# A change to a kernel

A Trainium2 kernel in Tile. Each change is traced through the code before it is run; then its result is given, and at the end why.

## The inputs

From the reference program:

~~~python
D_MODEL = 1024
BATCH = 1
SEQ = 1024
DEPTH = 1
CHUNK = 64
Q_BLOCK = 128
HEAD_DIM_A = 64
N_HEADS_A = D_MODEL // (2 * HEAD_DIM_A)
ATTN_WIDTH = N_HEADS_A * 2 * HEAD_DIM_A
ROPE_THETA = 10000.0
POOL_WINDOWS = (2, 4, 8, 16)
POOL_GROUPS = len(POOL_WINDOWS)
POOL_WIDTH = D_MODEL // 2
POOL_GROUP_DIM = POOL_WIDTH // POOL_GROUPS
N_BRANCHES = 2
IN_WIDTH = 3 * ATTN_WIDTH + POOL_WIDTH + N_BRANCHES * D_MODEL
SPLIT_POINTS = (ATTN_WIDTH, 2 * ATTN_WIDTH, 3 * ATTN_WIDTH, 3 * ATTN_WIDTH + POOL_WIDTH)
N_GROUPS = 4
EXPERTS_PER_GROUP = 8
N_EXPERTS = N_GROUPS * EXPERTS_PER_GROUP
TOP_K = 2
EXPERT_FF = D_MODEL // 2
MOE_BLOCK = 256
LN_EPS = 1e-5
RMS_EPS = 1e-5
ALPHA = (2.0 * DEPTH) ** 0.25
BETA = (8.0 * DEPTH) ** -0.25
NEG_INF = -1e30
kernel_name = 'hybrid_diffattn_pool_hmoe_deepnorm'
_first_inputs = setup_inputs
_narrow_inputs = setup_inputs
~~~

The reference program's inputs, by name, type and shape:

~~~text
x: float32 [1, 1024, 1024]
positions: int32 [1, 1024]
w_in: float32 [1, 1024, 5632]
gate_bias: float32 [1, 2048]
lam_vecs: float32 [1, 4, 64]
subln_gain: float32 [1, 128]
w_pool: float32 [1, 4, 128, 128]
pool_scale: float32 [1, 512]
w_branch_a: float32 [1, 1024, 1024]
w_branch_b: float32 [1, 512, 1024]
w_out: float32 [1, 1024, 1024]
ln1_gain: float32 [1, 1024]
ln1_bias: float32 [1, 1024]
w_router_group: float32 [1, 1024, 4]
b_router_group: float32 [1, 4]
w_router_expert: float32 [1, 1024, 32]
b_router_expert: float32 [1, 32]
w_gate_up: float32 [1, 32, 1024, 1024]
w_down: float32 [1, 32, 512, 1024]
ln2_gain: float32 [1, 1024]
ln2_bias: float32 [1, 1024]
~~~

## The kernel

This version passes the check below. Parts that the changes do not touch are left out, as marked.

~~~python
import math
from collections import deque
from contextlib import ExitStack
from functools import partial
import numpy as np
import concourse.bass as bass
import concourse.tile as tile
from concourse import mybir
F32 = mybir.dt.float32
F32R = mybir.dt.float32r
BF = mybir.dt.bfloat16
I32 = mybir.dt.int32
AF = mybir.ActivationFunctionType
OP = mybir.AluOpType
AX = mybir.AxisListType
IO = bass.IndirectOffsetOnAxis
DRAM = bass.MemoryType.DRAM
PSUM = bass.MemoryType.PSUM
T = 1024
D = 1024
NH = 8
NE = 32
CAP = 96
NBLK = -(-T // CAP)
ROWS = NBLK * CAP
MAXB = 2 * T // CAP
ALPHA = 2.0 ** 0.25
LAMBDA_INIT = 0.8 - 0.6 * math.exp(-0.3 * 0)
EPS = 1e-5
MAGIC = 1.5 * 2.0 ** 23
NEG = -1e30
BIG = 1e30
RS_BITS, RS_C, RS_K = float(0x5F1FFFF9), 2.38924456, 1 / 0.703952253
PE_N = 0.4167
LN2 = math.log(2.0)
W_BUFS = 5
NS = 15
NS2 = 9
NM = 3
M_AT = (13, 16, 17)
PRE = 5
MOE_ENG = ()
WH_BUFS = 5
XT_BUFS = 1
HT_BUFS = 1
Y_BUFS = 2
NXG = 4
COUNT_AT = 1
ROPE_POOL = (1,)
SQ_HI = 1
SQ_LO = 1
MEAN_LAG = 1
B = tuple(2300.0 + 550.0 * i for i in range(8))
FR = (0.5, 0.25, 0.25)
S5_LATE = ((32, "turn", 6),)
S5 = {
    1: (),
    2: ((13, "turn", 0), (15, "route", 0)),
    3: ((1, "turn", 1), (3, "route", 1), (8, "places", 0), (11, "turn", 2), (13, "place", 0), (13, "route", 2), (14, "places", 1)),
    4: ((2, "place", 1), (4, "places", 2), (10, "turn", 3), (10, "place", 2), (12, "route", 3)),
    5: ((3, "places", 3), (10, "turn", 4), (10, "place", 3), (12, "route", 4)),
    7: ((3, "places", 4), (10, "turn", 5), (10, "place", 4), (12, "route", 5), (21, "places", 5), (26, "place", 5)) + S5_LATE,
}
S5_END = (("logits", 6), ("route", 6), ("turn", 7), ("weights", 6), ("logits", 7), ("route", 7), ("places", 6), ("weights", 7), ("place", 6), ("places", 7), ("place", 7))
Y_OUT = (6, 7)
COMB = ()
M4 = 4
LN2_ORDER = tuple(range(8))
DVE_STATS = (0, 4)
LN2_LAST = 7
C_ID = 0
C_IOTA, C_FREQ, C_RCNT, C_P, C_DOWN, C_PAY, C_N = 128, 224, 225, 241, 242, 250, 314
P_GB, P_SUB, P_PS, P_N = 0, 16, 17, 21
def constants():
# ... lines 75 to 78 left out
    c[:, C_FREQ] = np.tile(freq, 4)
# ... lines 80 to 86 left out
def table():
    t = np.zeros((NE, NBLK, CAP, 4), np.float32)
    t[..., 0] = 4 * T
    t[..., 1] = T + np.arange(NE)[:, None, None] // 8 * CAP + np.arange(CAP)
    return t.reshape(NE * ROWS, 4)
def body(tc, ctx, A, out):
    nc = tc.nc
    PE, ACT, DVE, POOL, SP = nc.tensor, nc.scalar, nc.vector, nc.gpsimd, nc.sync
    cp = ctx.enter_context(tc.tile_pool(name="cp", bufs=1))
    S = ctx.enter_context(tc.tile_pool(name="S", bufs=NS))
    smp = tc.tile_pool(name="sm", bufs=1)
    sm = smp.__enter__()
    dr = ctx.enter_context(tc.tile_pool(name="dr", bufs=1, space=DRAM))
    uid = [0]
    ph3 = tc.tile_pool(name="ph3", reuse_waits="tile", bufs=1)
    ph = {"ph3": ph3.__enter__()}
    def nm(s):
        uid[0] += 1
        return f"{s}{uid[0]}"
    def slot(shape, dt, name):
        return S.tile([128] + shape, dt, name=nm(name), tag="S", bufs=NS)
    def slot2(shape, dt, name):
        return ph["S2"].tile([128] + shape, dt, name=nm(name), tag="S2", bufs=NS2)
    def raw4(shape, name="raw", dt=F32):
        return sm.tile([128] + shape, dt, name=nm(name), tag="raw4", bufs=2)
    def st(shape, name="st", dt=F32):
        return sm.tile([128] + shape, dt, name=nm(name), tag="st", bufs=8)
    def os_(shape, name="os", dt=F32):
        return ph["ph3"].tile([128] + shape, dt, name=nm(name), tag="os" if len(shape) < 2 else "os2", bufs=6 if len(shape) < 2 else 1)
    def tiny(shape, name, dt=F32, bufs=2):
        return (ph["S2"] if "S2" in ph else sm).tile([128] + shape, dt, name=nm(name), tag="t_" + name, bufs=bufs)
    def r(ap):
        return ap.bitcast(F32)
    def split(hi, lo, src):
        ACT.copy(hi, src)
        DVE.tensor_sub(lo, src, r(hi))
    def rsqrt_steps(y, x, q):
        return [
            lambda: (ACT.activation(y, x.bitcast(I32), AF.Exp, scale=-0.5 * LN2 / 2 ** 23, bias=rs_b),
                     ACT.activation(q, y, AF.Square)),
            lambda: (DVE.tensor_mul(x, x, q), DVE.scalar_tensor_tensor(q, x, -4.2, x, op0=OP.add, op1=OP.mult)),
            lambda: (DVE.scalar_tensor_tensor(q, q, 7.0, x, op0=OP.add, op1=OP.mult),
                     DVE.scalar_tensor_tensor(y, q, -7.0, y, op0=OP.add, op1=OP.mult)),
        ]
    def mm3(ps, a, b, start, stop):
        PE.matmul(ps, a[0], b[0], start=start, stop=False)
        PE.matmul(ps, a[0], b[1], start=False, stop=False)
        PE.matmul(ps, a[1], b[0], start=False, stop=stop)
    cst = cp.tile([128, C_N], F32, name="cst")
    par = cp.tile([128, P_N], F32, name="par")
    ident = cst[:, C_ID:C_ID + 128]
    eps = cp.tile([128, 1], F32, name="eps")
    DVE.memset(eps, EPS)
    rs_b = cp.tile([128, 1], F32, name="rs_b")
    DVE.memset(rs_b, 0.5 * LN2 * (127 - 0.0430))
    gain8 = cp.tile([128, 1], F32, name="gain8")
    neglam = cp.tile([128, 1], F32, name="neglam")
    RQ = [dr.tile([4, 32, 6, T], F32, name=f"RQ{p}") for p in range(4)]
    RK = [dr.tile([4, 32, 4, T], F32, name=f"RK{p}") for p in range(4)]
    RV = [dr.tile([2, T, 256], F32, name=f"RV{p}") for p in range(4)]
    OT = [dr.tile([128, 2, T], F32, name=f"OT{h}") for h in range(6)]
    Z = [dr.tile([128, T], F32, name=f"Z{m}") for m in range(8)]
    G0 = [dr.tile([128, T], F32, name=f"G0{m}") for m in range(8)]
    X1 = dr.tile([T, D], F32, name="X1")
    Y = dr.tile([T + 4 * CAP, D], F32, name="Y")
    TAB = dr.tile([NE * ROWS, 4], F32, name="TAB")
    order = A["order"]
    where = {k: i for i, k in enumerate(order)}
    n_half = 2 * where["wo", 0] + W_BUFS
    raws, halves = {}, {}
    state = {"conv": 0, "fill": 0.0}
    def w_load(i):
        if i < len(order) and i not in raws:
            raws[i] = raw4([1024], "wraw")
            SP.dma_start(raws[i], A["w1"][i])
    def w_ahead(n):
        while state["conv"] < min(n, n_half):
            j = state["conv"]
            w_load(j // 2)
            t = sm.tile([128, 2, 512], F32R, name=nm("w"), tag="w", bufs=W_BUFS)
            split(t[:, 0], t[:, 1], raws[j // 2][:, 512 * (j % 2):512 * (j % 2) + 512])
            halves[j] = t
            state["conv"] = j + 1
            if j % 2:
                w_load(j // 2 + 1)
                w_load(j // 2 + 2)
    def wt(key, j):
        i = 2 * where[key] + j
        w_ahead(i + 1)
        return halves[i].rearrange("p h (a b) -> p h a b", a=2 if key[0] == "v" else 4)
    def w_done(key, j):
        i = 2 * where[key] + j
        halves.pop(i)
        w_ahead(i + 1 + W_BUFS)
    xT = []
    ps1 = tc.tile_pool(name="ps1", reuse_waits="tile", bufs=8, space=PSUM)
    p1 = ps1.__enter__()
    pu = [[p1.tile([128, 512], F32, name=f"pu{m}{h}", tag="u", bufs=8) for h in range(2)] for m in range(4)]
    tabs = slot([2, T], F32, "tabs")
    tt = slot([2, T], F32, "tt")
    pf = slot([2, T], F32, "pf")
    for k in range(8):
        xr = raw4([T], "xr")
        SP.dma_start(xr, A["xT"][k])
        ur = st([512], "ur")
        SP.dma_start(ur, A["wu"][k])
        xt = slot([2, T], F32R, "xT")
        split(xt[:, 0], xt[:, 1], xr)
        xT.append(xt)
        uh, ul = st([512], "uh", F32R), st([512], "ul", F32R)
        split(uh, ul, ur)
        for m in range(4):
            for h in range(2):
                c, t = slice(m * 128, m * 128 + 128), slice(h * 512, h * 512 + 512)
                mm3(pu[m][h], (uh[:, c], ul[:, c]), (xt[:, 0, t], xt[:, 1, t]), k == 0, k == 7)
        if k == 1:
            lam_v = st([256], "lam_v")
            ACT.dma_start(cst, A["cst"])
            ACT.dma_start(par, A["par"])
            ACT.dma_start(lam_v, bass.AP(tensor=A["lam"].tensor, offset=0, ap=[[0, 128], [1, 256]]))
            ACT.dma_start(pf[:, 1].bitcast(I32), bass.AP(tensor=A["pos"].tensor, offset=0, ap=[[0, 128], [1, T]]))
            DVE.tensor_scalar(gain8, par[:, P_SUB:P_SUB + 1], (1.0 - LAMBDA_INIT) * -5.0 / 16, None, op0=OP.mult)
    w_ahead(W_BUFS)
    uT = [slot([2, T], F32, "uT") for _ in range(2)]
    for m in range(4):
        for h in range(2):
            ACT.copy(uT[m // 2][:, m % 2, h * 512:h * 512 + 512], pu[m][h])
    ps1.__exit__(None, None, None)
    DVE.tensor_copy(pf[:, 0], pf[:, 1].bitcast(I32))
    ang, n = pf[:, 0], pf[:, 1]
    DVE.tensor_scalar(ang, pf[:, 0], cst[:, C_FREQ:C_FREQ + 1], None, op0=OP.mult)
# ... lines 218 to 220 left out
    PI = 3.1415925
    for j, shift in ((1, 0.0), (0, 0.25)):
        rr = tt[:, j]
        DVE.tensor_scalar(n, ang, 1.0 / (2 * math.pi), shift, op0=OP.mult, op1=OP.add)
        DVE.tensor_scalar(n, n, MAGIC, MAGIC, op0=OP.add, op1=OP.subtract)
# ... lines 226 to 228 left out
        if shift:
            DVE.tensor_scalar(rr, rr, math.pi / 2, PI, op0=OP.add, op1=OP.min)
            DVE.tensor_scalar(rr, rr, -PI, None, op0=OP.max)
        else:
            DVE.tensor_scalar(rr, rr, PI, -PI, op0=OP.min, op1=OP.max)
        ACT.activation(tabs[:, j], rr, AF.Sin)
# ... lines 235 to 241 left out
    DVE.tensor_scalar(neglam, neglam, LAMBDA_INIT, None, op0=OP.subtract)
    cosT, sinT = tabs[:, 0], tabs[:, 1]
    cur = {"f": 0}
    def F(shape, name="f"):
        n = cur["f"] = cur["f"] + 1
        settle(("f", n - cur["nF"]))
        return cur["F"].tile([128] + shape, F32, name=nm(name), tag="F", bufs=cur["nF"])
    post = deque()
    def later(f, *tags):
        post.append((f, tags))
    soon = deque()
    def tick(n=1):
        while n > 0 and (post or soon):
            if soon:
                soon.popleft()()
            else:
                post.popleft()[0]()
            n -= 1
    def settle(tag=None):
        while any(tag is None or tag in x[1] for x in post):
            tick()
    def g_v(p):
        w = [wt(("v", p, j // 2), j % 2) for j in range(4)]
        for tp in range(4):
            ps = F([2, 256], "pv")
            for s in range(2):
                t = slice((2 * tp + s) * 128, (2 * tp + s) * 128 + 128)
                for k in range(8):
                    ww = w[k // 2]
                    mm3(ps[:, s], (xT[k][:, 0, t], xT[k][:, 1, t]), (ww[:, 0, k % 2], ww[:, 1, k % 2]), k == 0, k == 7)
                    if tp == 3 and s and k % 2:
                        w_done(("v", p, k // 4), k // 2 % 2)
                    if k % 4 == 3:
                        yield 12 * 256 * PE_N
            def done(ps=ps, tp=tp):
                hi, lo = st([2, 256], "vh", F32R), st([2, 256], "vl", F32R)
                split(hi, lo, ps)
                for j, x in enumerate((hi, lo)):
                    SP.dma_start(RV[p][j, tp * 256:tp * 256 + 256].rearrange("(s q) c -> q s c", s=2), r(x))
            later(done, ("f", cur["f"]), ("v", p))
    def rows(ps, key, h, act, last):
        t = slice(h * 512, h * 512 + 512)
        for k in range(8):
            w = wt(key, k // 4)
            mm3(ps, (w[:, 0, k % 4], w[:, 1, k % 4]), (act[k][:, 0, t], act[k][:, 1, t]), k == 0, k == 7)
            if last and k % 4 == 3:
                w_done(key, k // 4)
            if k % 2:
                yield 6 * 512 * PE_N
    def g_qk(p, which):
        R, q = (RQ[p], True) if which == "q" else (RK[p], False)
        for h in range(2):
            t = slice(h * 512, h * 512 + 512)
# ... lines 295 to 297 left out
            fa = ("f", cur["f"])
            yield from rows(pA, ("qk", p, which, 0), h, xT, h)
            def mulA(j, tab, pA=pA, o=o):
                o[j] = st([512], "o")
                DVE.tensor_mul(o[j], pA, tab)
# ... lines 303 to 307 left out
            def mulB(j, tab, pB=pB, o=o):
                x = st([512], "x")
                DVE.tensor_mul(x, pB, tab)
                e = POOL if j in ROPE_POOL and p else DVE
                (e.tensor_add if j else e.tensor_sub)(o[j], o[j], x)
            def out(j, o=o, t=t):
                hi, lo = st([512], "rh", F32R), st([512], "rl", F32R)
                if q:
                    ACT.activation(hi, o[j], AF.Copy, scale=0.125)
                    DVE.scalar_tensor_tensor(lo, o[j], 0.125, r(hi), op0=OP.mult, op1=OP.subtract)
                else:
                    split(hi, lo, o[j])
                for b, x in ((j, hi), (2 + j, lo)) + (((4 + j, hi),) if q else ()):
                    SP.dma_start(R[:, :, b, t].rearrange("j r t -> (j r) t"), r(x))
# ... lines 322 to 371 left out
            def done(ps=ps, t=t):
                o = st([512], "go")
                ACT.activation(o, ps, AF.Identity, bias=par[:, P_GB + m:P_GB + m + 1])
                SP.dma_start(G0[m][:, t], o)
# ... lines 376 to 389 left out
    def run(*gens):
        for g in gens:
            for _ in g:
                tick()
    def load_k(h, m):
        Kt[h, m] = ph["ph3"].tile([128, T], F32R, name=nm("K"), tag="K", bufs=3)
        POOL.dma_start(Kt[h, m], RK[h // 2][2 * (h % 2) + m].rearrange("r b t -> (r b) t"))
    def load_q(h, half):
        Qt[h, half] = slot([2, 2, 512], F32R, "Q")
        b = RQ[h // 2]
        for m in range(2):
            for o in range(2):
                POOL.dma_start(Qt[h, half][:, o, m], b[2 * (h % 2) + m, :, 2 * o:2 * o + 4, half * 512:half * 512 + 512])
    def load_v(h):
        Vt[h] = slot([2, 8, 128], F32R, "V")
        for j in range(2):
            POOL.dma_start(Vt[h][:, j], RV[h // 2][j].rearrange("(k q) c -> q k c", q=128)[:, :, (h % 2) * 128:(h % 2) * 128 + 128])
    Kt, Qt, Vt, oT = {}, {}, {}, {}
    pooled, mixed, sig = [], [], {}
    ps2 = tc.tile_pool(name="ps2", reuse_waits="tile", bufs=8, space=PSUM)
    cur.update(F=ps2.__enter__(), nF=8)
    gp = g_pool()
    for i, _ in enumerate(g_v(0)):
# ... lines 413 to 431 left out
    tri = cp.tile([128, 128], BF, name="tri")
    one = cp.tile([128, 128], BF, name="one")
    cum = cp.tile([128, NE], BF, name="cum")
    first = cp.tile([128, 2, NE], F32, name="first")[:CAP]
    spare = cp.tile([128, 4, 8], F32, name="spare")[:CAP]
    POOL.iota(spare, pattern=[[CAP, 4], [0, 8]], base=T + 1, channel_multiplier=1, allow_small_or_imprecise_dtypes=True)
    DVE.memset(first, 0.0)
    entry = cp.tile([128, 8, 2], I32, name="entry")
# ... lines 440 to 442 left out
    mean_w = cp.tile([128, 128], F32R, name="mean_w")
# ... lines 444 to 446 left out
    ps3 = tc.tile_pool(name="ps3", reuse_waits="tile", bufs=1, space=PSUM)
    p3 = ps3.__enter__()
    cur.update(F=p3, nF=2)
    fq = []
    def fill(ns):
        state["fill"] += ns
        while state["fill"] > 0 and fq:
            try:
                state["fill"] -= next(fq[0])
                tick()
            except StopIteration:
                fq.pop(0)
        if not fq:
            tick(2)
    done = set()
    def tracked(key, g):
        yield from g
        done.add(key)
    def need(key):
        while key not in done:
            fill(500.0)
        settle(key)
        state["fill"] = min(state["fill"], 0.0)
    Pt, stat = {}, {}
    def score(h, i, m):
        W = 128 * (i + 1)
        if m == 0:
            Pt[h, i] = [ph["ph3"].tile([128, T], F32, name=nm("P"), tag="P", bufs=5) for _ in range(2)]
# ... lines 475 to 478 left out
        ps = p3.tile([128, T], F32, name=nm("ps"), tag="S", bufs=2)
# ... lines 480 to 486 left out
    def weigh(h, i):
        W = 128 * (i + 1)
        p, st_ = Pt[h, i], stat[h, i]
        DVE.reciprocal(st_[:, 2:4], st_[:, 2:4])
        DVE.tensor_mul(st_[:, 3:4], st_[:, 3:4], neglam)
        ACT.activation(p[1][:, :W], p[1][:, :W], AF.Copy, scale=st_[:, 3:4])
        if i in COMB:
            ACT.activation(p[0][:, :W], p[0][:, :W], AF.Copy, scale=st_[:, 2:3])
    def combine(h, i):
        W = 128 * (i + 1)
        p, st_ = Pt[h, i], stat.pop((h, i))
        if i in COMB:
            POOL.tensor_add(p[0][:, :W], p[0][:, :W], p[1][:, :W])
            return
        DVE.scalar_tensor_tensor(p[0][:, :W], p[0][:, :W], st_[:, 2:3], p[1][:, :W], op0=OP.mult, op1=OP.add)
    aT = {}
    def transp(h, i, g):
# ... lines 504 to 512 left out
        ps = p3.tile([128, 4, 128], F32, name=nm("tp"), tag="T", bufs=1)
# ... lines 514 to 518 left out
    def av(h, pr):
        while soon:
            tick()
        o = p3.tile([128, 2, 256], F32, name=nm("po"), tag="O", bufs=1)
        n = 2 * pr + 2
        parts = [(0, 0, 0)] + [(n - 1, a, b) for a, b in ((0, 0), (0, 1), (1, 0))] + [(0, 0, 1), (0, 1, 0)]
# ... lines 525 to 531 left out
        def halves_():
            if SQ_HI == 0:
                POOL.tensor_copy(sq[:, 0], q)
            elif SQ_HI == 1:
                ACT.activation(sq[:, 0], o[:, 0], AF.Square)
            else:
                DVE.tensor_copy(sq[:, 0], q)
            (DVE if SQ_LO else POOL).tensor_sub(sq[:, 1], q, r(sq[:, 0]))
        def mean():
            for j in range(2):
                PE.matmul(o[:, 1], mean_w, sq[:, j], start=j == 0, stop=j == 1)
            ACT.activation(x, o[:, 1], AF.Identity, bias=eps)
        def done():
            of = os_([256], "of")
            DVE.scalar_tensor_tensor(of, o[:, 0], gain8, y, op0=OP.mult, op1=OP.mult)
            if h >= 6:
                if pr == 0:
                    oT[h] = slot([2, T], F32R, "oT")
                split(oT[h][:, 0, t], oT[h][:, 1, t], of)
            else:
                hl = [os_([256], "ohl", F32R) for _ in range(2)]
                split(hl[0], hl[1], of)
                for j in range(2):
                    SP.dma_start(OT[h][:, j, t], r(hl[j]))
# ... lines 556 to 607 left out
    s2 = tc.tile_pool(name="S2", reuse_waits="tile", bufs=1)
    ph["S2"] = s2.__enter__()
    mg = {}
    def load_gz(m):
        g, z = slot2([T], F32, "g"), slot2([T], F32, "gz")
        SP.dma_start(g, G0[m])
        SP.dma_start(z, Z[m])
        ACT.activation(g, g, AF.Sigmoid)
        return g, z
    def merged(m, q):
        b = 4 if q < 3 else 2
        if m % b == 0:
            mg[m // b, q] = (slot if q < 3 else slot2)([b, 2, 256], F32R, "mg")
        return mg[m // b, q][:, m % b]
# ... lines 622 to 625 left out
    for m in range(8):
        if m < 7:
            gz[m + 1] = load_gz(m + 1)
        if m == M4:
            ps3.__exit__(None, None, None)
            ps4 = tc.tile_pool(name="ps4", reuse_waits="tile", bufs=8, space=PSUM)
            cur.update(F=ps4.__enter__(), nF=8)
        for h in range(2):
            t = slice(h * 512, h * 512 + 512)
            if m % 3 == 0 or m >= M4:
                ps = F([512], "pa")
            else:
                if h == 0:
                    pa = p3.tile([128, T], F32, name=nm("pa"), tag="S", bufs=2)
                ps = pa[:, t]
            for _ in rows(ps, ("wa", m), h, oT, h):
                pass
            x = st([512], "mt")
            DVE.tensor_mul(x, ps, gz[m][0][:, t])
            DVE.tensor_add(x, x, gz[m][1][:, t])
            for q in range(2):
                d = merged(m, 2 * h + q)
                split(d[:, 0], d[:, 1], x[:, 256 * q:256 * q + 256])
    ps4.__exit__(None, None, None)
    w_ahead(n_half)
    wo = {}
    whole = {}
    for i in range(4, 8):
        whole[i] = slot([2, D], F32R, "wo")
        if i % 2 == 0:
            raw = slot([2, 1024], F32, "wraw")
        raws[where["wo", i]] = raw[:, i % 2]
        SP.dma_start(raw[:, i % 2], A["w1"][where["wo", i]])
    for i in range(8):
        b = where["wo", i]
        for h in range(2):
            k, n = i // 4 * 4 + i % 2 * 2 + h, i // 2 % 2
            c = slice(h * 512, h * 512 + 512)
            if i > 3:
                wo[k, n] = whole[i][:, 0, c], whole[i][:, 1, c]
                split(*wo[k, n], raws[b][:, c])
            elif 2 * b + h in halves:
                wo[k, n] = halves[2 * b + h][:, 0], halves[2 * b + h][:, 1]
            else:
                w_load(b)
                wo[k, n] = st([512], "wo", F32R), st([512], "wo", F32R)
                split(*wo[k, n], raws[b][:, c])
    lnp = [slot2([D], F32, "lnp") for _ in range(2)]
    for j in range(2):
        SP.dma_start(lnp[j], bass.AP(tensor=A["ln"].tensor, offset=j * D, ap=[[0, 128], [1, D]]))
    ps5 = tc.tile_pool(name="ps5", reuse_waits="tile", bufs=1, space=PSUM)
# ... lines 677 to 690 left out
    wr = ph["S2"].tile([128, 8, 36], F32, name="wr")
    br = ph["S2"].tile([128, 36], F32, name="br")
# ... lines 693 to 696 left out
    def turned(x):
        xT1 = raw4([8, 128], "xT1")
        for g in range(2):
            px = p5.tile([128, 4, 128], F32, name=nm("px"), tag="X", bufs=2)
            for k in range(4):
                PE.transpose(px[:, k], x[:, (4 * g + k) * 128:(4 * g + k) * 128 + 128], ident)
            ACT.copy(xT1[:, 4 * g:4 * g + 4], px)
        return xT1
    def logits(xT1):
        pr = p5.tile([128, 512], F32, name=nm("pr"), tag="R", bufs=2)
        for k in range(8):
            PE.matmul(pr[:, :36], xT1[:, k], wr[:, k], start=k == 0, stop=k == 7)
        lg = tiny([36], "lg")
        DVE.tensor_add(lg, pr[:, :36], br)
        return lg, pr
    def route(j, lg, pr):
# ... lines 713 to 717 left out
        ACT.activation(eg, lg[:, 0:4], AF.Exp, bias=ngm, accum_out=sg)
        le, to = lg[:, 4:36].rearrange("p (g e) -> p g e", g=4), lambda v: v[:, :, None].to_broadcast([128, 4, 8])
        mx, f, oh, t = tiny([2, 4], "mx"), tiny([2, 4], "f"), tiny([2, 4, 8], "oh"), tiny([2, 4, 8], "t", bufs=1)
        tg, fg = tiny([4], "tg"), tiny([1], "fg")
# ... lines 722 to 737 left out
        M = tiny([2, NE], "M")
# ... lines 739 to 743 left out
    def weights(j, s, mx, G, eg):
        gm, ngm, sg, me, gp, m1, m2, nm1, e2, w = (s[:, i:i + 1] for i in range(10))
        eq = tiny([2, 4], "eq", bufs=1)
        for k, m in enumerate((m1, m2)):
            DVE.scalar_tensor_tensor(eq[:, k], mx[:, k], 1.0, G, op0=OP.mult, op1=OP.mult, accum_out=m)
        DVE.tensor_reduce(me, eg, AX.X, OP.max)
# ... lines 750 to 753 left out
        DVE.tensor_scalar(w, e2, 1.0, None, op0=OP.add)
# ... lines 755 to 757 left out
    def places(j, M, Ms, pr):
        pp = pr[:, 256:288]
        PE.matmul(pp, tri, Ms, start=True, stop=False)
        PE.matmul(pp, one, cum, start=False, stop=True)
        oh = st([2, CAP + 2 * NE], "ohr")
        at = tiny([2], "at")
# ... lines 764 to 766 left out
        for k in range(2):
            t = tiny([NE], "pt", bufs=1)
            DVE.scalar_tensor_tensor(t, M[:, k], 1.0, pp, op0=OP.mult, op1=OP.mult, accum_out=at[:, k:k + 1])
        for k in range(2):
# ... lines 771 to 773 left out
    def place(j, M, pr, oh, at):
        pf = pr[:CAP, 384:448]
        for k in range(2):
            PE.matmul(pf, oh[:, k, :CAP], oh[:, k, CAP:], start=k == 0, stop=k == 1)
        DVE.tensor_add(first, first, pf.rearrange("p (c e) -> p c e", c=2))
        sf = tiny([2], "sf")
        for k in range(2):
            t = tiny([NE], "pt", bufs=1)
            DVE.scalar_tensor_tensor(t, M[:, k], float(ROWS), cst[:, C_IOTA:C_IOTA + NE], op0=OP.mult, op1=OP.mult,
                                     accum_out=sf[:, k:k + 1])
        DVE.tensor_add(entry[:, j], sf, at)
    def store_rows(j):
        for k in range(2):
            q = POOL.indirect_dma_start(out=TAB, out_offset=IO(ap=entry[:, j, k:k + 1], axis=0), in_=pay[:, j, k], in_offset=None,
                                        bounds_check=NE * ROWS - 1, oob_is_err=False)
            for o in scat:
                tc.declare_no_dep(q.ins, o.ins, reason="other rows of the table")
            scat.append(q)
    tl = [{} for _ in range(8)]
    def begin(j):
        xx = tl[j]["x"] = slot2([D], F32, "xx")
        POOL.dma_start(xx, A["x"][j * 128:j * 128 + 128])
        tl[j]["w"] = [p5.tile([128, 512], F32, name=nm("pw"), tag="W", bufs=4) for _ in range(2)]
        tl[j]["s"] = tiny([12], "bs")
    def mix(j, k, n):
        t = slice((j % 2) * 128, (j % 2) * 128 + 128)
        b = 4 if j < 6 else 2
        d = mg[k // b, j // 2][:, k % b]
        mm3(tl[j]["w"][n], (d[:, 0, t], d[:, 1, t]), wo[k, n], k == 0, k == 7)
    def residual(j, n):
        c, x = slice(n * 512, n * 512 + 512), tl[j]["x"]
        DVE.scalar_tensor_tensor(x[:, c], x[:, c], ALPHA, tl[j]["w"][n], op0=OP.mult, op1=OP.add)
        DVE.bn_stats(tl[j]["s"][:, 6 * n:6 * n + 6], x[:, c])
    def norm(j):
        x = tl[j]["x"]
        layer_norm(tiny, x, tl[j]["s"], x, *lnp)
        POOL.dma_start(X1[j * 128:j * 128 + 128], x)
    def step(what, j):
        if what == "turn":
            x = tl[j]["x"]
            tl[j]["t"] = turned(x)
            y = slot2([D], F32, "yy") if j in Y_OUT else x
            POOL.tensor_scalar(y, x, ALPHA, None, op0=OP.mult)
            POOL.dma_start(Y[j * 128:j * 128 + 128], y)
# ... lines 818 to 827 left out
        elif what == "places":
            tl[j]["p"] = places(j, *tl[j]["m"][:3])
        else:
            place(j, *tl[j]["p"])
            if j < 6:
                store_rows(j)
    with tc.manual_schedule(engines={mybir.EngineType.PE, mybir.EngineType.Activation}):
        for group in ((0, 1), (2,), (3,), (4,), (5,), (6, 7)):
            for j in group:
                begin(j)
            todo = list(S5[group[-1]])
            i = 0
            for n in range(2):
                for j in group:
                    for k in range(8):
                        while todo and todo[0][0] <= i:
                            step(*todo.pop(0)[1:])
                        mix(j, k, n)
                        i += 1
                    if i == 32:
                        for s_ in todo:
                            step(*s_[1:])
                    residual(j, n)
# ... lines 851 to 857 left out
    mo = ctx.enter_context(tc.tile_pool(name="mo", reuse_waits="tile", bufs=1))
    p6p = tc.tile_pool(name="ps6", reuse_waits="tile", bufs=1, space=PSUM)
    p6 = p6p.__enter__()
    def mt(shape, name, dt, bufs):
        return mo.tile([128] + shape, dt, name=nm(name), tag=name, bufs=bufs)
    def rt(shape, name, dt, bufs):
        return mt(shape, name, dt, bufs)[:CAP]
    def pt(shape, name, bufs, rows=128):
        return p6.tile([128] + shape, F32, name=nm(name), tag=name, bufs=bufs)[:rows]
    def extra(shape, name, dt=F32):
        return mo.tile([128] + shape, dt, name=nm(name), tag="M", bufs=NM)
    idx = rt([3, NE], "idx", I32, 1)
    tok, wgt = first[:, 0], first[:, 1]
    def rows_at(c, pad):
        no = rt([NE], "no", F32, 3)
        if isinstance(pad, bass.AP) and pad.shape[1] == NE:
            DVE.scalar_tensor_tensor(no, tok, 0.0, pad, op0=OP.is_equal, op1=OP.mult)
        else:
            DVE.tensor_scalar(no, tok, 0.0, pad, op0=OP.is_equal, op1=OP.mult)
        DVE.scalar_tensor_tensor(idx[:, c], tok, -1.0, no, op0=OP.add, op1=OP.add)
    rows_at(2, pay[:CAP, 0, 0, 3:4])
    xgs = [rt([D], f"xg{i}", F32, 1) for i in range(NXG)]
    def turn_to(n, name):
        return mt([2, n, CAP], name, F32R, {8: XT_BUFS, 4: HT_BUFS}[n])
    def transposed(src, n, name, t=None):
        t = t or turn_to(n, name)
        for g in range(0, n, 4):
            p = pt([4, CAP], "X", 3)
            for k in range(4):
                PE.transpose(p[:, k], src[:, (g + k) * 128:(g + k) * 128 + 128], ident[:CAP, :CAP])
            split(t[:, 0, g:g + 4], t[:, 1, g:g + 4], p)
        return t
    stream = [(e - (c > 3), c) for e in range(NE + 1) for c in range(6) if 0 <= e - (c > 3) < NE]
    expert = [8 * (i % 4) + i // 4 for i in range(NE)]
    pieces = {}
    def ahead(n):
        while len(pieces) < min(n, len(stream)):
            i = len(pieces)
            e, c = stream[i]
            w = slot([4, 512], F32, "we") if i % (NS + NM) not in M_AT else extra([4, 512], "we")
            q = SP.dma_start(w, A["we"][expert[e], c].rearrange("p (k n) -> p k n", k=4))
            tc.keep_in_program_order(q)
            pieces[e, c] = w
    split_ = {}
    def weights_(e, c, g):
        if (e, c, g) in split_:
            return split_[e, c, g]
        ahead(stream.index((e, c)) + 1)
        h = split_[e, c, g] = mt([2, 512], "wh", F32R, WH_BUFS)
        split(h[:, 0], h[:, 1], pieces[e, c][:, g])
        return h
    def product(ps, x, e, c, k0):
        for g in range(4):
            h, k = weights_(e, c, g), k0 + g
            mm3(ps, (x[:, 0, k], x[:, 1, k]), (h[:, 0], h[:, 1]), k == 0, k == (3 if c >= 4 else 7))
    ahead(13)
    ysc = []
    gat = []
    def gather(e):
        x = xgs[e % NXG]
        q = POOL.indirect_dma_start(out=x, out_offset=None, in_=X1, in_offset=IO(ap=idx[:, 2 * (e < NXG), expert[e]:expert[e] + 1], axis=0),
                                bounds_check=T - 1, oob_is_err=False)
        gat.append(q)
        return x
    def gu_half(e, x, c):
        ps = pt([512], "gu", 3, CAP)
        product(ps, x, e, c, 0)
        product(ps, x, e, c + 1, 4)
        return ps
    def hidden(h, g, u):
        ACT.activation(h, g, AF.Silu)
        DVE.tensor_mul(h, h, u)
        return h
    def down(e, hT):
        y = rt([D], "y", F32, Y_BUFS)
        for n in range(2):
            d = pt([512], "dn", 2, CAP)
            product(d, hT, e, 4 + n, 0)
            ACT.activation(y[:, n * 512:n * 512 + 512], d, AF.Copy, scale=wgt[:, expert[e]:expert[e] + 1])
        q = POOL.indirect_dma_start(out=Y, out_offset=IO(ap=idx[:, 1, expert[e]:expert[e] + 1], axis=0), in_=y, in_offset=None,
                                    bounds_check=T + 4 * CAP - 1, oob_is_err=True, compute_op=OP.add)
        for i, o in enumerate(ysc):
            if i % 4 != e % 4:
                tc.declare_no_dep(q.ins, o.ins, reason="another group's rows of Y")
        ysc.append(q)
    def count():
        pc = pt([2 + 2 * NE + 1], "X", 3)
        v, b = mt([3], "cv", F32, 1)[:NE], mt([2 * NE + 1], "cb", BF, 1)[:NE]
        nb, end = v[:, 0:1], v[:, 1:2]
        PE.matmul(pc[:NE, 0:1], cum, one[:, 0:1], start=True, stop=True)
        DVE.tensor_scalar(nb, pc[:NE, 0:1], 1.0 / CAP, -0.5 - 0.5 / CAP, op0=OP.mult, op1=OP.add)
        DVE.tensor_scalar(nb, nb, MAGIC, MAGIC, op0=OP.add, op1=OP.subtract)
        DVE.tensor_scalar(nb, nb, 0.0, None, op0=OP.max)
        DVE.tensor_copy(b[:, 2 * NE:], nb)
        PE.matmul(pc[:NE, 1:2], tri[:NE, :NE], b[:, 2 * NE:], start=True, stop=True)
        DVE.tensor_add(end, pc[:NE, 1:2], nb)
        DVE.tensor_scalar(b[:, :NE], cst[:NE, C_IOTA:C_IOTA + NE], end, None, op0=OP.is_ge)
        DVE.tensor_scalar(b[:, NE:2 * NE], b[:, :NE], nb, None, op0=OP.mult)
        po = pc[:1, 2:]
        PE.matmul(po, one[:NE, 0:1], b, start=True, stop=True)
        ov, ovi = mt([NE], "ov", F32, 1)[:1], mt([2 * NE + 1], "ovi", I32, 1)[:1]
        DVE.tensor_copy(ovi, po)
        DVE.tensor_sub(ov, cst[:1, C_IOTA:C_IOTA + NE], po[:, NE:2 * NE])
        DVE.tensor_scalar(ovi[:, NE:2 * NE], ov, 1.0, float(CAP), op0=OP.add, op1=OP.mult)
        return ovi
    def overflow(x, ovi):
        n_more = nc.values_load(ovi[0:1, 2 * NE:], min_val=0, max_val=MAXB)
        with tc.For_i(0, n_more, 1) as i:
            sp = [mybir.EngineType.SP]
            e = nc.values_load(ovi[0:1, bass.ds(i, 1)], engines=sp, min_val=0, max_val=NE - 1)
            s0 = nc.values_load(ovi[0:1, bass.ds(i + NE, 1)], engines=sp, min_val=0, max_val=ROWS - CAP)
            rows_ = rt([4], "rows", F32, 1)
            SP.dma_start(rows_, TAB.rearrange("(e s) c -> e s c", e=NE)[bass.ds(e, 1), bass.ds(s0, CAP)].rearrange("a s c -> s (a c)"))
            ri = rt([2], "ri", I32, 1)
            DVE.tensor_copy(ri, rows_[:, 0:2])
            POOL.indirect_dma_start(out=x, out_offset=None, in_=X1, in_offset=IO(ap=ri[:, 0:1], axis=0),
                                    bounds_check=T - 1, oob_is_err=False)
            def flat(src, n, name):
                t = extra([n, CAP], name)
                for g in range(0, n, 4):
                    p = pt([4, CAP], "X", 3)
                    for k in range(4):
                        PE.transpose(p[:, k], src[:, (g + k) * 128:(g + k) * 128 + 128], ident[:CAP, :CAP])
                    ACT.copy(t[:, g:g + 4], p)
                return t
            def whole(ps, x, c, k0, last):
                w = extra([4, 512], "we")
                SP.dma_start(w, A["we"][bass.ds(e, 1), c].rearrange("a p (k n) -> p (a k) n", k=4))
                for k in range(4):
                    PE.matmul(ps, x[:, k0 + k], w[:, k], start=k0 + k == 0, stop=k0 + k == last)
            xT1 = flat(x, 8, "xTo")
            g, u = pt([512], "gu", 3, CAP), pt([512], "gu", 3, CAP)
            for ps, c in ((g, 0), (u, 2)):
                whole(ps, xT1, c, 0, 7)
                whole(ps, xT1, c + 1, 4, 7)
            h = extra([512], "h")[:CAP]
            ACT.activation(h, g, AF.Silu)
            DVE.tensor_mul(h, h, u)
            hT1 = flat(h, 4, "hTo")
            y = rt([D], "y", F32, Y_BUFS)
            for n in range(2):
                d = pt([512], "dn", 2, CAP)
                whole(d, hT1, 4 + n, 0, 3)
                ACT.activation(y[:, n * 512:n * 512 + 512], d, AF.Copy, scale=rows_[:, 2:3])
            POOL.indirect_dma_start(out=Y, out_offset=IO(ap=ri[:, 1:2], axis=0), in_=y, in_offset=None,
                                    bounds_check=T + 4 * CAP - 1, oob_is_err=True, compute_op=OP.add)
    with tc.high_priority():
        gx = {e: gather(e) for e in range(NXG)}
    rows_at(1, spare.rearrange("p g e -> p (g e)"))
    rows_at(0, 4.0 * T)
    with tc.issue_after(gat[-1].ins):
        for j in (6, 7):
            store_rows(j)
    with ExitStack() as order_:
        if MOE_ENG:
            order_.enter_context(tc.manual_schedule(engines=set(getattr(mybir.EngineType, n) for n in MOE_ENG)))
        x, h = turn_to(8, "xT"), rt([512], "h", F32, 1)
        ahead(NS + NM)
        for g in range(PRE):
            weights_(0, g // 4, g % 4)
        transposed(gx.pop(0), 8, "xT", x)
        for e in range(NE):
            if e == COUNT_AT:
                ov = count()
            if e + NXG < NE:
                gx[e + NXG] = gather(e + NXG)
            g = gu_half(e, x, 0)
            hT = transposed(h, 4, "hT") if e else None
            u = gu_half(e, x, 2)
            hidden(h, g, u)
            if e + 1 < NE:
                x = transposed(gx.pop(e + 1), 8, "xT")
            if e:
                down(e - 1, hT)
    ln2 = slot([2, D], F32, "ln2")
    for j in range(2):
        SP.dma_start(ln2[:, j], bass.AP(tensor=A["ln"].tensor, offset=(2 + j) * D, ap=[[0, 128], [1, D]]))
    down(NE - 1, transposed(h, 4, "hT"))
    overflow(xgs[0], ov)
    zs = []
    for j in range(8):
        if j % 2 == 0:
            zp = slot([2, D], F32, "z")
        zs.append(zp[:, j % 2])
        SP.dma_start(zs[j], Y[j * 128:j * 128 + 128])
    ACT.activation(ln2[:, 0], ln2[:, 0], AF.Copy, scale=-5.0 / 16)
    warm = mt([1], "warm", F32, 1)
    ACT.activation(warm, eps, AF.Exp)
    os, vs = {}, {}
    def sums(j, i):
        if j not in DVE_STATS:
            v, o = vs[j], os[j // 2][:, j % 2]
            if i == 0:
                ACT.activation(o, zs[j], AF.Copy, scale=1.0 / D, accum_out=v[:, 0:1])
            else:
                ACT.activation(o, zs[j], AF.Square, bias=v[:, 0:1], scale=-1.0, accum_out=v[:, 4:5])
    def variance(j):
        z, v = zs[j], vs[j]
        var = v[:, 1:2]
        if j in DVE_STATS:
            b = mt([12], "bn", F32, 2)
            for h in range(2):
                DVE.bn_stats(b[:, 6 * h:6 * h + 6], z[:, 512 * h:512 * h + 512])
            DVE.bn_aggr(v[:, 0:2], b)
            DVE.tensor_scalar(var, var, EPS, None, op0=OP.add)
        else:
            DVE.tensor_scalar(var, v[:, 4:5], 1.0 / D, EPS, op0=OP.mult, op1=OP.add)
    def halves(j):
        n = 2 if j == LN2_LAST else 1
        return [slice(i * (D // n), (i + 1) * (D // n)) for i in range(n)]
    def first_root(j):
        v = vs[j]
        vs[j, "r"] = steps = rsqrt_steps(v[:, 2:3], v[:, 1:2], v[:, 3:4])
        steps[0]()
    def centred(j):
        DVE.scalar_tensor_tensor(zs[j], zs[j], vs[j][:, 0:1], ln2[:, 0], op0=OP.subtract, op1=OP.mult)
    def finish(j):
        o, y = os[j // 2][:, j % 2], vs[j][:, 2:3]
        for s in vs[j, "r"][1:]:
            s()
        for c in halves(j):
            DVE.scalar_tensor_tensor(o[:, c], zs[j][:, c], y, ln2[:, 1, c], op0=OP.mult, op1=OP.add)
            SP.dma_start(out[j * 128:j * 128 + 128, c], o[:, c])
    for j in range(8):
        if j % 2 == 0:
            os[j // 2] = slot([2, D], F32, "o")
        vs[j] = mt([5], "v", F32, 8)
    with tc.manual_schedule(engines={mybir.EngineType.Activation, mybir.EngineType.DVE}):
        j = LN2_ORDER + (None, None)
        variance(j[0])
# ... lines 1088 to 1101 left out
def arrange(x, positions, w_in, gate_bias, lam_vecs, subln_gain, w_pool, pool_scale, w_branch_a, w_branch_b, w_out,
            ln1_gain, ln1_bias, w_router_group, b_router_group, w_router_expert, b_router_expert, w_gate_up, w_down,
            ln2_gain, ln2_bias):
    a = lambda v: np.asarray(v)
    x, w_in = a(x)[0], a(w_in)[0]
    blocks, order = [], []
    def add(key, w):
        order.append(key)
        blocks.append(np.ascontiguousarray(w).reshape(128, 1024))
    def cols(w, c):
        return w[:, c].reshape(-1, 128, len(c)).transpose(1, 0, 2)
    r32 = np.arange(32)
    def qk(p, which):
        base = 0 if which == "q" else 1024
        for j in range(2):
            c = np.concatenate([base + (2 * p + m // 2) * 128 + (m % 2) * 64 + 32 * j + r32 for m in range(4)])
            add(("qk", p, which, j), cols(w_in, c))
    def v(p):
        w = cols(w_in, 2048 + p * 256 + np.arange(256))
        for j in range(2):
            add(("v", p, j), w[:, 4 * j:4 * j + 4])
    def gate(col, m):
        add(("g", col, m), cols(w_in, 3584 + col * 1024 + m * 128 + np.arange(128)))
# ... lines 1125 to 1140 left out
    for m in range(8):
        add(("wa", m), cols(wa, m * 128 + np.arange(128)))
    for k0 in (0, 4):
        for n in range(2):
            w = cols(wo, n * 512 + np.arange(512))
            for k in (k0, k0 + 2):
                add(("wo", k0 + 2 * n + k // 2 % 2), w[:, k:k + 2])
    par = np.zeros((128, P_N), np.float32)
    par[:, P_GB:P_GB + 16] = a(gate_bias)[0].reshape(16, 128).T
# ... lines 1150 to 1152 left out
    wr = np.concatenate([a(w_router_group)[0], a(w_router_expert)[0]], 1).reshape(8, 128, 36).transpose(1, 0, 2)
    gu, dn = a(w_gate_up)[0], a(w_down)[0]
    gu = gu.reshape(NE, 2, 4, 128, 2, 512).transpose(0, 4, 1, 3, 2, 5).reshape(NE, 4, 128, 2048)
    dn = dn.reshape(NE, 4, 128, 2, 512).transpose(0, 3, 2, 1, 4).reshape(NE, 2, 128, 2048)
    return dict(
        x=np.ascontiguousarray(x), xT=np.ascontiguousarray(x.T).reshape(8, 128, T), pos=a(positions).reshape(1, T),
        wu=np.ascontiguousarray(w_in[:, 3072:3584]).reshape(8, 128, 512), w1=np.stack(blocks), par=par,
        lam=a(lam_vecs).reshape(1, 256), cst=constants(), tab=table(), zero=np.zeros((4 * CAP, D), np.float32), wr=np.ascontiguousarray(wr), br=br,
        ln=np.stack([a(ln1_gain)[0], a(ln1_bias)[0], a(ln2_gain)[0], a(ln2_bias)[0]]),
        we=np.concatenate([gu, dn], 1),
    ), order
def kernel(**inputs):
    import concourse.bacc as bacc
    from concourse.bass_utils import run_bass_kernel_spmd
    nc = bacc.Bacc("TRN2", target_bir_lowering=False, num_devices=1)
    arrays, order = arrange(**inputs)
    A, feed = {"order": order}, {}
    for name, a in arrays.items():
        feed[f"in_{name}_dram"] = a
        A[name] = nc.dram_tensor(f"in_{name}_dram", a.shape, mybir.dt.from_np(a.dtype), kind="ExternalInput").ap()
    out = nc.dram_tensor("out_0_dram", (T, D), F32, kind="ExternalOutput").ap()
    with tile.TileContext(nc) as tc, ExitStack() as ctx:
        body(tc, ctx, A, out)
    res = run_bass_kernel_spmd(nc, [feed], core_ids=[0])
    return res.results[0]["out_0_dram"].reshape(1, T, D)
~~~

## The check

Each version is built for the chip and then run in the instruction-level simulator with its race detector on. The run must end, and the outputs must be finite and agree with the reference within bounds. A version can fail by a data race, a semaphore race, a deadlock, NaN or inf, wrong values, a read of memory that it has not written, or a refusal by the build. The simulator fills memory that was never written with NaN and refuses most reads of bytes that still belong to an earlier tile. Tile gives a tile its slot at its first write; tiles of one tag take their slots in the order in which the code first writes them, while other ready work may be reordered; a deadlock over slots is found when the kernel is built.

## Change 1, to the kernel above

~~~diff
--- before.py
+++ after.py
@@ -36,16 +36,13 @@
 W_BUFS = 5
 NS = 15
 NS2 = 9
-NM = 3
-M_AT = (13, 16, 17)
-PRE = 5
-MOE_ENG = ()
+NM = 1
+M_AT = (13,)
 WH_BUFS = 5
 XT_BUFS = 1
 HT_BUFS = 1
 Y_BUFS = 2
 NXG = 4
-COUNT_AT = 1
 ROPE_POOL = (1,)
 SQ_HI = 1
 SQ_LO = 1
@@ -879,14 +876,15 @@
     xgs = [rt([D], f"xg{i}", F32, 1) for i in range(NXG)]
     def turn_to(n, name):
         return mt([2, n, CAP], name, F32R, {8: XT_BUFS, 4: HT_BUFS}[n])
-    def transposed(src, n, name, t=None):
-        t = t or turn_to(n, name)
+    def transposes(src, n):
+        ps = []
         for g in range(0, n, 4):
-            p = pt([4, CAP], "X", 3)
+            ps.append(pt([4, CAP], "X", 3))
             for k in range(4):
-                PE.transpose(p[:, k], src[:, (g + k) * 128:(g + k) * 128 + 128], ident[:CAP, :CAP])
-            split(t[:, 0, g:g + 4], t[:, 1, g:g + 4], p)
-        return t
+                PE.transpose(ps[-1][:, k], src[:, (g + k) * 128:(g + k) * 128 + 128], ident[:CAP, :CAP])
+        return ps
+    def taken(t, g, p):
+        split(t[:, 0, 4 * g:4 * g + 4], t[:, 1, 4 * g:4 * g + 4], p)
     stream = [(e - (c > 3), c) for e in range(NE + 1) for c in range(6) if 0 <= e - (c > 3) < NE]
     expert = [8 * (i % 4) + i // 4 for i in range(NE)]
     pieces = {}
@@ -898,18 +896,29 @@
             q = SP.dma_start(w, A["we"][expert[e], c].rearrange("p (k n) -> p k n", k=4))
             tc.keep_in_program_order(q)
             pieces[e, c] = w
-    split_ = {}
-    def weights_(e, c, g):
-        if (e, c, g) in split_:
-            return split_[e, c, g]
-        ahead(stream.index((e, c)) + 1)
-        h = split_[e, c, g] = mt([2, 512], "wh", F32R, WH_BUFS)
-        split(h[:, 0], h[:, 1], pieces[e, c][:, g])
-        return h
-    def product(ps, x, e, c, k0):
-        for g in range(4):
-            h, k = weights_(e, c, g), k0 + g
-            mm3(ps, (x[:, 0, k], x[:, 1, k]), (h[:, 0], h[:, 1]), k == 0, k == (3 if c >= 4 else 7))
+    parts = [(e, c, g) for e, c in stream for g in range(2)]
+    ring = deque()
+    todo = {}
+    def split_next():
+        if state["split"] < len(parts):
+            e, c, g = parts[state["split"]]
+            state["split"] += 1
+            ahead(stream.index((e, c)) + 1)
+            h = mt([2, 2, 512], "wh", F32R, WH_BUFS)
+            split(h[:, 0], h[:, 1], pieces[e, c][:, 2 * g:2 * g + 2])
+            ring.append(h)
+    def put(n, f, *a):
+        todo.setdefault(state["used"] + n, []).append(partial(f, *a))
+    def product(ps, x, c, k0):
+        for g in range(2):
+            h = ring.popleft()
+            for i in range(2):
+                k = k0 + 2 * g + i
+                mm3(ps, (x[:, 0, k], x[:, 1, k]), (h[:, 0, i], h[:, 1, i]), k == 0, k == (3 if c >= 4 else 7))
+            state["used"] += 1
+            split_next()
+            for f in todo.pop(state["used"], ()):
+                f()
     ahead(13)
     ysc = []
     gat = []
@@ -919,47 +928,53 @@
                                 bounds_check=T - 1, oob_is_err=False)
         gat.append(q)
         return x
-    def gu_half(e, x, c):
+    def gu_half(x, c):
         ps = pt([512], "gu", 3, CAP)
-        product(ps, x, e, c, 0)
-        product(ps, x, e, c + 1, 4)
+        product(ps, x, c, 0)
+        product(ps, x, c + 1, 4)
         return ps
-    def hidden(h, g, u):
-        ACT.activation(h, g, AF.Silu)
-        DVE.tensor_mul(h, h, u)
-        return h
-    def down(e, hT):
-        y = rt([D], "y", F32, Y_BUFS)
-        for n in range(2):
-            d = pt([512], "dn", 2, CAP)
-            product(d, hT, e, 4 + n, 0)
-            ACT.activation(y[:, n * 512:n * 512 + 512], d, AF.Copy, scale=wgt[:, expert[e]:expert[e] + 1])
+    def scatter(e, y):
         q = POOL.indirect_dma_start(out=Y, out_offset=IO(ap=idx[:, 1, expert[e]:expert[e] + 1], axis=0), in_=y, in_offset=None,
                                     bounds_check=T + 4 * CAP - 1, oob_is_err=True, compute_op=OP.add)
         for i, o in enumerate(ysc):
             if i % 4 != e % 4:
                 tc.declare_no_dep(q.ins, o.ins, reason="another group's rows of Y")
         ysc.append(q)
+    def weighted(e, y, n, d):
+        ACT.activation(y[:, n * 512:n * 512 + 512], d, AF.Copy, scale=wgt[:, expert[e]:expert[e] + 1])
+        if n:
+            scatter(e, y)
+    def down(e, hT):
+        y = rt([D], "y", F32, Y_BUFS)
+        for n in range(2):
+            d = pt([512], "dn", 2, CAP)
+            product(d, hT, 4 + n, 0)
+            put(1, weighted, e, y, n, d)
     def count():
-        pc = pt([2 + 2 * NE + 1], "X", 3)
+        pc = pt([512], "gu", 3)[:, :2 + 2 * NE + 1]
+        ov, ovi = mt([NE], "ov", F32, 1)[:1], mt([2 * NE + 1], "ovi", I32, 1)[:1]
         v, b = mt([3], "cv", F32, 1)[:NE], mt([2 * NE + 1], "cb", BF, 1)[:NE]
         nb, end = v[:, 0:1], v[:, 1:2]
         PE.matmul(pc[:NE, 0:1], cum, one[:, 0:1], start=True, stop=True)
+        yield
         DVE.tensor_scalar(nb, pc[:NE, 0:1], 1.0 / CAP, -0.5 - 0.5 / CAP, op0=OP.mult, op1=OP.add)
         DVE.tensor_scalar(nb, nb, MAGIC, MAGIC, op0=OP.add, op1=OP.subtract)
         DVE.tensor_scalar(nb, nb, 0.0, None, op0=OP.max)
         DVE.tensor_copy(b[:, 2 * NE:], nb)
+        yield
         PE.matmul(pc[:NE, 1:2], tri[:NE, :NE], b[:, 2 * NE:], start=True, stop=True)
+        yield
         DVE.tensor_add(end, pc[:NE, 1:2], nb)
         DVE.tensor_scalar(b[:, :NE], cst[:NE, C_IOTA:C_IOTA + NE], end, None, op0=OP.is_ge)
         DVE.tensor_scalar(b[:, NE:2 * NE], b[:, :NE], nb, None, op0=OP.mult)
         po = pc[:1, 2:]
+        yield
         PE.matmul(po, one[:NE, 0:1], b, start=True, stop=True)
-        ov, ovi = mt([NE], "ov", F32, 1)[:1], mt([2 * NE + 1], "ovi", I32, 1)[:1]
+        yield
         DVE.tensor_copy(ovi, po)
         DVE.tensor_sub(ov, cst[:1, C_IOTA:C_IOTA + NE], po[:, NE:2 * NE])
         DVE.tensor_scalar(ovi[:, NE:2 * NE], ov, 1.0, float(CAP), op0=OP.add, op1=OP.mult)
-        return ovi
+        yield ovi
     def overflow(x, ovi):
         n_more = nc.values_load(ovi[0:1, 2 * NE:], min_val=0, max_val=MAXB)
         with tc.For_i(0, n_more, 1) as i:
@@ -973,7 +988,7 @@
             POOL.indirect_dma_start(out=x, out_offset=None, in_=X1, in_offset=IO(ap=ri[:, 0:1], axis=0),
                                     bounds_check=T - 1, oob_is_err=False)
             def flat(src, n, name):
-                t = extra([n, CAP], name)
+                t = slot([n, CAP], F32, name)
                 for g in range(0, n, 4):
                     p = pt([4, CAP], "X", 3)
                     for k in range(4):
@@ -981,7 +996,7 @@
                     ACT.copy(t[:, g:g + 4], p)
                 return t
             def whole(ps, x, c, k0, last):
-                w = extra([4, 512], "we")
+                w = slot([4, 512], F32, "we")
                 SP.dma_start(w, A["we"][bass.ds(e, 1), c].rearrange("a p (k n) -> p (a k) n", k=4))
                 for k in range(4):
                     PE.matmul(ps, x[:, k0 + k], w[:, k], start=k0 + k == 0, stop=k0 + k == last)
@@ -990,7 +1005,7 @@
             for ps, c in ((g, 0), (u, 2)):
                 whole(ps, xT1, c, 0, 7)
                 whole(ps, xT1, c + 1, 4, 7)
-            h = extra([512], "h")[:CAP]
+            h = slot([512], F32, "h")[:CAP]
             ACT.activation(h, g, AF.Silu)
             DVE.tensor_mul(h, h, u)
             hT1 = flat(h, 4, "hTo")
@@ -1008,31 +1023,44 @@
     with tc.issue_after(gat[-1].ins):
         for j in (6, 7):
             store_rows(j)
-    with ExitStack() as order_:
-        if MOE_ENG:
-            order_.enter_context(tc.manual_schedule(engines=set(getattr(mybir.EngineType, n) for n in MOE_ENG)))
+    state.update(split=0, used=0)
+    with tc.manual_schedule(engines={mybir.EngineType.PE, mybir.EngineType.Activation, mybir.EngineType.DVE}):
         x, h = turn_to(8, "xT"), rt([512], "h", F32, 1)
         ahead(NS + NM)
-        for g in range(PRE):
-            weights_(0, g // 4, g % 4)
-        transposed(gx.pop(0), 8, "xT", x)
+        for _ in range(WH_BUFS):
+            split_next()
+        for g, p in enumerate(transposes(gx.pop(0), 8)):
+            taken(x, g, p)
         for e in range(NE):
-            if e == COUNT_AT:
-                ov = count()
+            if e == 1:
+                counting, found = count(), []
+                for n in (1, 2, 5, 6, 9, 10):
+                    put(n, lambda: found.append(next(counting)))
             if e + NXG < NE:
                 gx[e + NXG] = gather(e + NXG)
-            g = gu_half(e, x, 0)
-            hT = transposed(h, 4, "hT") if e else None
-            u = gu_half(e, x, 2)
-            hidden(h, g, u)
+            g = gu_half(x, 0)
+            if e:
+                hT = turn_to(4, "hT")
+                put(1, taken, hT, 0, transposes(h, 4)[0])
+            put(2, ACT.activation, h, g, AF.Silu)
+            u = gu_half(x, 2)
             if e + 1 < NE:
-                x = transposed(gx.pop(e + 1), 8, "xT")
+                x = turn_to(8, "xT")
+                for i, p in enumerate(transposes(gx.pop(e + 1), 8)):
+                    put(1 + i, taken, x, i, p)
+            put(3 if 0 < e < NE - 1 else 1, DVE.tensor_mul, h, h, u)
             if e:
                 down(e - 1, hT)
+        hT = turn_to(4, "hT")
+        taken(hT, 0, transposes(h, 4)[0])
+        down(NE - 1, hT)
+        for n in sorted(todo):
+            for f in todo.pop(n):
+                f()
+    ov = found[-1]
     ln2 = slot([2, D], F32, "ln2")
     for j in range(2):
         SP.dma_start(ln2[:, j], bass.AP(tensor=A["ln"].tensor, offset=(2 + j) * D, ap=[[0, 128], [1, D]]))
-    down(NE - 1, transposed(h, 4, "hT"))
     overflow(xgs[0], ov)
     zs = []
     for j in range(8):
~~~

### Trace

1. The hunks, in the diff's order.
   - Constants: `NM` goes 3 to 1, `M_AT` becomes `(13,)`; `PRE`, `MOE_ENG` and `COUNT_AT` go.
   - `transposed` becomes `transposes` (PE only, tag "X") plus `taken` (ACT and DVE copies into xT or hT).
   - `weights_` becomes `split_next` with `ring`; the tag "wh" tile grows from `[2, 512]` to `[2, 2, 512]`, 5 buffers. `put` and `todo` defer work by a count of parts used.
   - `gu_half`, `down`, `scatter` and `weighted` are recast; the y copies are deferred.
   - `count` becomes a generator and takes its PSUM tile from tag "gu".
   - `overflow` takes its tiles from tag "S" instead of "M".
   - The expert loop gets a manual order on PE, ACT and DVE, and calls `put` for the copies, Silu and product.

2. Names. `partial` and `deque` are imported. `state.update(split=0, used=0)` precedes every call of `split_next`, `put` and `product`. The earlier list `todo` of the router loop is finished with before `todo = {}`. `found[-1]` is the `ovi` yielded by the sixth `next`, and six puts exist: keys +1, +2, +5, +6, +9, +10. No name is used before its binding.

3. SBUF space. Does the net growth fit? "wh" rises by 20480 bytes per partition and "M" falls by 16384.
   - mo: idx 384, no 384, xg 16384, xT 6144, hT 3072, wh 40960, M 8192, y 8192, h 2048, small tiles padded to 32 bytes about 1088; sum 86848.
   - S: 15 × 8192 = 122880.
   - cp as printed: about 3040.
   - 212768 against about 208 KiB. The Trainium skill's SBUF page gives about 208 KiB usable after the descriptor scratch. The printed tiles just fit, provided the left-out lines close the earlier pools and add nothing to cp. That is close, but not a refusal shown by printed lines.

4. Order of the weight parts. `parts` follows `stream`: (0,0..3), (1,0..3), (0,4), (0,5), (2,0..3), and so on to (31,4), (31,5), two parts each, 384 in all. Consumption is `gu_half(x, 0)`, `gu_half(x, 2)`, `down(e - 1, hT)`, which pops c 0,1,2,3 of e and then 4,5 of e-1. The final `down(NE - 1, hT)` takes the last four. `k = k0 + 2 * g + i` covers 0..7, or 0..3 for c ≥ 4, so start and stop match. The ring agrees with the stream.

5. "wh" slots. Five tiles are split first. Part 1 pops tile 0, its matmuls are emitted, then `split_next` writes tile 5 into tile 0's slot. For that slot the ACT copy waits for matmuls already earlier in PE order, so the ring alone forms no cycle.

6. Deferred copies: does `taken` on x always precede the matmuls that read x? In `product`, the order is `h = ring.popleft()`, the `mm3` calls, `state["used"] += 1`, `split_next()`, then `todo.pop(state["used"], ())`. A put of n=1 therefore runs after the matmuls of the next part.

7. Trip e=0 by hand. x is filled directly by `taken(x, g, p)` before the loop. `gu_half(x, 0)` makes used 1..4. `put(2, ACT.activation, h, g, AF.Silu)` gets key 6. `gu_half(x, 2)` makes used 5..8 and Silu runs at 6. Then `x = turn_to(8, "xT")` binds a new tile, and `put(1 + i, taken, x, i, p)` gives keys 9 and 10. The multiply gets key 9. `if e: down(e - 1, hT)` is skipped, because e is 0. Used stays at 8.

8. Trip e=1. `g = gu_half(x, 0)` starts its first part with the new x. It emits `mm3(ps, (x[:, 0, k], x[:, 1, k]), ...)` for k = 0 and k = 1, six matmuls. Only after them does used become 9, and `taken(x, 0, p)` writes x groups 0..3. So those six matmuls read xT before any instruction has written that tile.
   The part at used 10 reads k = 2, 3, which key 9 wrote. Key 10 then writes 4..7, in time for the third part. The fault is confined to k = 0, 1 of expert index 1, and it is certain.

9. Could something else have written it? `transposes` writes only PSUM tiles of tag "X". With `XT_BUFS = 1` the one slot was the previous x's, and the new tile gets a slot at its first write, the ACT copy inside `taken`, which stands after the matmuls. No earlier line writes the new tile, and no scheduling freedom can mend it: the write follows the read in program order, so Tile would hold it as a write after a read.

10. Middle trip, e=5. After `gu_half(x, 2)`, keys +1 and +2 fall within the four parts of `down(4, hT)`; x is whole before trip 6. The multiply at +3 is also inside `down`, before the next `transposes(h, 4)`. `put(1, taken, hT, 0, ...)` lands in the first part of the u half, ahead of `down`. The fault is e=0's alone.

11. Last trip, e=31. No new x. The multiply at +1 runs in the first part of `down(30, hT)`. Then `transposes(h, 4)` and `taken` go directly before `down(31, hT)`. The last `weighted` has a key past the end and is run by the `sorted(todo)` loop, which also issues its scatter.

12. PSUM. X 3 + gu 3 + dn 2 is 8 banks. "gu" order: g0, u0, g1, pc, u1, g2, u2. pc takes g0's slot, free after Silu at key 6. u1 takes u0's, free after the multiply at 9. u2 takes pc's, whose last read is at key 18, before trip 2 begins at 21. Count's three matmul groups share pc's bank, but each result is read before the next start. This closes.

13. The y tile and scatter: each scatter is traced after both halves of y are written, and `Y_BUFS = 2` frees by the earlier scatter. `overflow` uses at most "S" tiles of 8192 bytes, one per first write, within 15 slots. Nothing further here.

14. Weighing. The certain fault is step 8: the first matmuls of expert 1 read an xT tile that nothing has written, in a slot last held by the previous xT. It shows as a refused read of another tile's bytes. The tight space of step 3 is only possible. The forecast is a read of memory not written or still another tile's.

Verdict before the run: it reads memory that it has not written, or goes out of bounds (chance of passing: 4 in 100).

### Result

The version read memory that it had not written, or went out of bounds.

~~~text
RuntimeError: Attempt to read data for sbuf tensor xT1660_9750 (id: 1262) accessed memory that's potentially conflicting with
  - xT1638_9635 (line 859, 
~~~

## Trying a fix

Step 8 found it: `xT1660` is the x made in trip 0 and `xT1638`, at line 859 of the cut message, the first x in that slot. With no `down` in trip 0, its copies must be emitted before trip 1. Only that trip needs this.

~~~diff
--- before.py
+++ after.py
@@ -1048,5 +1048,8 @@
                 x = turn_to(8, "xT")
                 for i, p in enumerate(transposes(gx.pop(e + 1), 8)):
-                    put(1 + i, taken, x, i, p)
+                    if e:
+                        put(1 + i, taken, x, i, p)
+                    else:
+                        taken(x, i, p)
             put(3 if 0 < e < NE - 1 else 1, DVE.tensor_mul, h, h, u)
             if e:
~~~

Both copies of the second x now stand after the last matmuls on the first x and before the first on the second, so one xT slot suffices. Trip 0's multiply still runs at key 9, before h is transposed at 12. Later trips keep their order, with `down` between copies and use. The PSUM rotation closes too. What remains is a fault hidden by the first, in the count, the y copies or the overflow loop; none is found in the printed lines. Chance of passing: 88 in 100.

The patched version passed the check.

The patched version passed in the simulator; it was not run on a chip. The patch cures the fault: trip 0 writes x before trip 1 reads it. "its copies must be emitted before trip 1" holds only for the first copy. The second, at key 10, already stood ahead of its readers, so trip 0 gives up that deferral without need. Every later trip keeps the deferral.

## Why change 1 failed

The rule comes from the code's emission order and the message: a tile must be written before the matmul that reads it, and the simulator refuses most reads of bytes that still belong to an earlier tile. Before the change, `transposed` called `split` for each group before it returned the tile, so no product could be emitted ahead of the copies. A chip would likely read expert 0's stale values for k = 0 and 1 and give wrong sums (not run).

The trace in hindsight. Steps 7 and 8 decided it: key 9 against used 8, and six matmuls emitted before the first copy. Step 9 closed the escape through another writer, and step 10 rightly confined the fault to trip 0. Step 14 put the refused read ahead of a slot cycle at the build, and so it came out.

Step 3 rested on left-out lines: its close fit excluded anything they add to `cp`. The first result settles that doubt, since the version built and ran. The pass of the patched version, which keeps the `gu`, count, `y` and last-trip code, agrees with steps 11 to 13 in the simulator.

To carry over. When copies into a tile are deferred by a count of later work, check every trip that lacks a conditional stage, as trip 0 here lacks `down`, and confirm that each copy is still emitted before the first matmul that reads what it writes.
